# A change to a kernel

A Trainium2 kernel in Tile. Each change is traced through the code before it is run; then its result is given, and at the end why.

## The inputs

From the reference program:

~~~python
D_MODEL = 1024
BATCH = 1
SEQ = 512
DEPTH = 2
CHUNK = 64
RET_HEADS = 4
RET_DK = 128
RET_DV = 256
CA_HEADS = 8
CA_DH = 64
CA_LEFT_CHUNKS = 8
REL_CLIP = 256
DA_HEADS = 4
DA_DH = 64
Q_BLOCK = 128
FFN_HIDDEN = -(-8 * D_MODEL // (3 * 256)) * 256
ROPE_THETA = 10000.0
LN_EPS = 1e-5
NEG_INF = -1e30
DEEPNORM_ALPHA = (2.0 * DEPTH) ** 0.25
DEEPNORM_BETA = (8.0 * DEPTH) ** -0.25
N_BRANCHES = 3
RET_QK_W = RET_HEADS * RET_DK
RET_V_W = RET_HEADS * RET_DV
CA_W = CA_HEADS * CA_DH
DA_QK_W = 2 * DA_HEADS * DA_DH
DA_V_W = DA_HEADS * 2 * DA_DH
IN_WIDTHS = (RET_QK_W, RET_QK_W, RET_V_W, RET_V_W, CA_W, CA_W, CA_W, DA_QK_W, DA_QK_W, DA_V_W, N_BRANCHES * D_MODEL)
IN_IS_VALUE = (False, False, True, False, False, False, True, False, False, True, False)
IN_TOTAL = sum(IN_WIDTHS)
kernel_name = "hybrid_retention_chunkattn_diffattn_deepnorm"
~~~

The reference program's inputs, by name, type and shape:

~~~text
x: float32 [1, 512, 1024]
w_in: float32 [2, 1024, 9216]
ret_norm_g: float32 [2, 256]
ca_rel_bias: float32 [2, 8, 513]
da_lambda_q1: float32 [2, 64]
da_lambda_k1: float32 [2, 64]
da_lambda_q2: float32 [2, 64]
da_lambda_k2: float32 [2, 64]
da_norm_g: float32 [2, 128]
w_branch_a: float32 [2, 1024, 1024]
w_branch_b: float32 [2, 512, 1024]
w_branch_c: float32 [2, 512, 1024]
b_merge: float32 [2, 3072]
w_out: float32 [2, 1024, 1024]
ln1_g: float32 [2, 1024]
ln1_b: float32 [2, 1024]
w_ffn_in: float32 [2, 1024, 5632]
w_ffn_out: float32 [2, 2816, 1024]
ln2_g: float32 [2, 1024]
ln2_b: float32 [2, 1024]
~~~

## The kernel

This version passes the check below. Parts that the changes do not touch are left out, as marked.

~~~python
import functools
import math
from contextlib import ExitStack
import numpy as np
import concourse.bass as bass
import concourse.tile as tile
from concourse import mybir
from concourse._compat import with_exitstack
from concourse.masks import make_identity
F32 = mybir.dt.float32
F32R = mybir.dt.float32r
AF = mybir.ActivationFunctionType
ALU = mybir.AluOpType
P = 128
S = 512
D = 1024
NT = S // P
KT = D // P
DEPTH = 2
CHUNK = 64
RET_HEADS, RET_DK, RET_DV = 4, 128, 256
CA_HEADS, CA_DH = 8, 64
DA_HEADS, DA_DH = 4, 64
REL_CLIP = 256
FFN = 2816
FT = FFN // P
LN_EPS = 1e-5
NEG = -1e30
ALPHA = (2.0 * DEPTH) ** 0.25
ROPE_THETA = 10000.0
RQ, RK, RV, RG, CQ, CK, CV, DQ, DK, DV, GATE = (
# ... lines 32 to 38 stand in the diff
GROUPS = [(0, 4), (8, 4)]
REST = 16
@with_exitstack
def trunk(ctx, tc, x_in, xT_in, w_in, ret_norm_g, da_norm_g, lq1, lk1, lq2, lk2, w_a, w_b, w_c, b_merge, w_out,
          ln1_g, ln1_b, w_ffn_in, w_ffn_out, ln2_g, ln2_b, rel, rope_ret, rope_da, decay, out):
    nc = tc.nc
    ctx.enter_context(nc.allow_low_precision("float32 operands are carried exactly as pairs of float32r"))
    cpool = ctx.enter_context(tc.tile_pool(name="cpool", bufs=1))
    small = ctx.enter_context(tc.tile_pool(name="small", bufs=6))
    gp = ctx.enter_context(tc.tile_pool(name="gp", bufs=NSLOT))
    wst = ctx.enter_context(tc.tile_pool(name="wst", bufs=NSTAGE))
    wsp = ctx.enter_context(tc.tile_pool(name="wsp", bufs=AHEAD))
    psp = ctx.enter_context(tc.tile_pool(name="psp", bufs=8, space=bass.MemoryType.PSUM))
    dram = ctx.enter_context(tc.tile_pool(name="dram", bufs=1, space=bass.MemoryType.DRAM))
    ident = cpool.tile([P, P], F32, name="ident")
    make_identity(nc, ident)
    saved = [dram.tile([S, D], F32, name=f"saved{i}") for i in range(2 * DEPTH - 1)]
# ... lines 56 to 58 left out
    def g(dt=F32, name="g"):
        return gp.tile([P, 512], dt, tag="g", name=name)
    def f(ap):
        return ap.bitcast(F32)
    def bank(name="ps"):
        return psp.tile([P, 512], F32, tag="ps", name=name)
    class Pair:
        def __init__(self, name="pr"):
            self.hi = g(F32R, name + "h")
            self.lo = g(F32R, name + "l")
    class HalfPair:
        def __init__(self, name="pr"):
            t = g(F32R, name)
            self.hi, self.lo = t[:, :256], t[:, 256:]
    def triangle(name):
        return [Pair(name), Pair(name), HalfPair(name)]
    def part_hi(hi, src, scale=None):
# ... lines 76 to 79 left out
    def part_lo(lo, src, hi, scale=None):
# ... lines 81 to 84 left out
    def split(pr, src, cols=slice(None), scale=None):
        part_hi(pr.hi[:, cols], src, scale)
        part_lo(pr.lo[:, cols], src, pr.hi[:, cols], scale)
    def mm3(ps, lh, ll, rh, rl, start, stop, onto=False):
        nc.tensor.matmul(ps, lh, rh, start=start, stop=False, skip_group_check=onto)
        nc.tensor.matmul(ps, lh, rl, start=False, stop=False, skip_group_check=onto)
        nc.tensor.matmul(ps, ll, rh, start=False, stop=stop, skip_group_check=onto)
    class Wt:
        def __init__(self, pieces, nk, later=False):
            ncol = sum(ap.shape[1] for ap in pieces)
            n = nk * ncol
            st = wst.tile([P, 2048], F32, tag="st", name="st")[:, :n].rearrange("p (k c) -> p k c", k=nk)
            hi = wsp.tile([P, 2048], F32R, tag="wh", name="wh")[:, :n]
            lo = wsp.tile([P, 2048], F32R, tag="wl", name="wl")[:, :n]
# ... lines 99 to 107 left out
        def load(self, a, b):
            c0 = 0
            for ap in self.pieces:
                w = ap.shape[1]
                nc.sync.dma_start(self.st[:, a:b, c0:c0 + w], ap.rearrange("(k p) c -> p k c", p=P)[:, a:b])
                c0 += w
        def split(self, a, b):
            return [nc.scalar.copy(self.hi[:, a:b], self.st[:, a:b]),
                    nc.vector.tensor_sub(self.lo[:, a:b], self.st[:, a:b], f(self.hi[:, a:b]))]
    class Halves:
        def __init__(self, w, r0, kh, cols=(0, 512)):
            self.w, self.r0, self.kh, self.cols = w, r0, kh, cols
# ... lines 120 to 122 left out
        def load(self, i, j):
            t = wst.tile([P, 2048], F32, tag="st", name="st")[:, :512 * self.kh]
            t = t.rearrange("p (k c) -> p k c", k=self.kh)
            nc.sync.dma_start(t, self.src(i, j))
            return t
# ... lines 128 to 134 left out
        def g(self):
            return self.block(self.__dict__.pop("c"))
    class Chain(Halves):
# ... lines 138 to 141 left out
        def m1(self):
# ... lines 143 to 168 left out
        def early(self):
            self.first = self.load(0, 0)
# ... lines 171 to 216 left out
        def __init__(self, st, nk, later=False):
            n = 512 * nk
            self.nk, self.st = nk, st
            self.hi = wsp.tile([P, 2048], F32R, tag="wh", name="wh")[:, :n].rearrange("p (k c) -> p k c", k=nk)
            self.lo = wsp.tile([P, 2048], F32R, tag="wl", name="wl")[:, :n].rearrange("p (k c) -> p k c", k=nk)
            nc.scalar.copy(self.hi, st)
            if not later:
                self.low()
# ... lines 225 to 229 left out
        A, B = slice(0, 256), slice(256, 512)
        def __init__(self, p1=None, p2=None):
            self.use = {}
            if p1 is not None:
                self.put("m1", p1, self.A)
                self.put("m2", p2, self.A)
                self.put("h", p2, self.B)
        def put(self, name, pr, sl):
            self.use[name] = pr.hi[:, sl], pr.lo[:, sl]
        def left(self, t1, t2, scale=None):
# ... lines 240 to 247 left out
        def right(self, t1, t2, scale=None):
# ... lines 249 to 257 left out
        def __init__(self, a11, a21):
            self.a11, self.a21 = a11, a21
            self.each = [Quarters(), Quarters()]
        def put(self, name, pr):
            for i, q in enumerate(self.each):
                q.put(name, pr, slice(256 * i, 256 * i + 256))
        def part(self, name, src):
            pr = Pair("q" + name)
            split(pr, src)
            self.put(name, pr)
# ... lines 268 to 281 left out
        def rest(self):
            nc.vector.tensor_sub(self.a21, self.a11, self.a21)
            self.part("g", self.a21)
            self.part("h", self.a22)
    def product(acts, name, j, wt, ps=None):
        onto, sl = ps is not None, slice(P * j, P * j + P)
        ps = ps if onto else bank("pf")
        for k in range(wt.nk):
            hi, lo = acts[k].use[name]
            mm3(ps, hi[:, sl], lo[:, sl], wt.hi[:, k], wt.lo[:, k], k == 0 and not onto, k == wt.nk - 1, onto)
        return ps
    def proj_T(act, wt, c0, nk=KT, ps=None, half=None):
        ps = bank("pt") if ps is None else ps
        sl = slice(0, S) if half is None else slice(256 * half, 256 * half + 256)
        for k in range(nk):
            a = act[k]
            mm3(ps[:, sl], wt.hi[:, k, c0:c0 + P], wt.lo[:, k, c0:c0 + P], a.hi[:, sl], a.lo[:, sl],
                k == 0, k == nk - 1)
        return ps
# ... lines 301 to 310 left out
    A, B = slice(0, 64), slice(64, 128)
    class QK:
        def __init__(self):
            self.q = [g(F32R, "qs") for _ in range(2)]
            self.k = [g(F32R, "ks") for _ in range(2)]
            self.kl = [g(F32R, "kl") for _ in range(2)]
            nc.gpsimd.memset(f(self.kl[0][B]), 0.0)
            nc.gpsimd.memset(f(self.kl[1][A]), 0.0)
# ... lines 319 to 331 left out
    def softmax_num(qk, j, tb, E):
        sums = small.tile([P, NT], F32, tag="sums", name="sums")
        mx = small.tile([P, NT], F32, tag="mx", name="mx")
# ... lines 335 to 359 left out
        for hf in range(2):
# ... lines 361 to 363 left out
        for hf in range(2):
            nc.sync.dma_start(r[hf], src[:, 512 * hf:512 * hf + 512].to_broadcast([P, 512]))
        return r
    class Norm:
        def __init__(self, z, gcol, bcol, gam, bet, xT, dst, rows=None):
            self.__dict__.update(z=z, gcol=gcol, bcol=bcol, gam=gam, bet=bet, xT=xT, dst=dst, rows=rows)
            self.st = [small.tile([P, 4, 6], F32, tag="bn", name="bn") for _ in range(NT)]
            self.seen = [0] * NT
            self.banks = {}
# ... lines 373 to 412 left out
        def to_T(self, hf, ks=range(KT)):
            cols = slice(256 * hf, 256 * hf + 256)
            for k in ks:
                if self.xT[k] is None:
                    self.xT[k] = Pair("xT")
                src = self.banks[hf][k // 2][:, 256 * (k % 2):256 * (k % 2) + 256]
                if self.rows is None:
                    t = g(name="lnt")[:, :256]
                else:
                    if k not in self.rows:
                        self.rows[k] = g(name="xf")
                    t = self.rows[k][:, cols]
                nc.scalar.activation(t, src, AF.Identity, scale=self.gcol[:, k:k + 1], bias=self.bcol[:, k:k + 1])
                split(self.xT[k], t, cols=cols)
        def natural(self, t):
            for hf in range(2):
                z = self.z[t][hf]
                tc.keep_in_program_order(nc.vector.tensor_mul(z, z, self.gam[hf]))
                tc.keep_in_program_order(nc.vector.tensor_add(z, z, self.bet[hf]))
                nc.sync.dma_start(self.dst[P * t:P * t + P, 512 * hf:512 * hf + 512], z)
    items, behind = [], {}
# ... lines 434 to 441 stand in the diff
            for fn in pending.pop(0):
                fn()
    def run_items():
        ready, at = [], 0
        def fetch():
            nonlocal at
            specs, at = items[at][0], at + 1
            ready.append([])
            if at == 1:
                ready[-1] += first_blocks(*specs)
# ... lines 452 to 463 stand in the diff
            while pending:
                between()
    warm = bank("warm")
    for _ in range(16):
        nc.tensor.transpose(warm[:, :P], ident, ident)
    def first_blocks(*specs):
        wts = [Wt(*sp, later=True) for sp in specs]
        steps = [(0, 1), (1, 2), (2, 4), (4, 6), (6, 8)]
        assert steps[-1][1] == KT
        def load_x(k, eng):
            xfs[0][k] = g(name="xf")
            eng.dma_start(xfs[0][k], xT_in[P * k:P * k + P])
        load_x(0, nc.scalar)
        for a, b in steps:
            for i, wt in enumerate(wts[:2]):
# ... lines 479 to 485 stand in the diff
            tc.keep_in_program_order(cast(pr.hi, src))
            tc.keep_in_program_order(nc.vector.tensor_sub(pr.lo, src, f(pr.hi)))
        ready(0, nc.vector.tensor_copy)
        for a, b in steps:
            for i, wt in enumerate(wts[:2]):
                for ins in wt.split(a, b):
# ... lines 492 to 500 stand in the diff
    xqs = [{} for _ in range(DEPTH + 1)]
    hooks, opening, opening_fn = {}, {}, {}
    def quarters(l):
        xqs[l].update({k: Quarters(xTs[l][k], xTs[l][k + 4]) for k in range(4)})
    def layer(l):
        lambda_init = 0.8 - 0.6 * math.exp(-0.3 * l)
        xT, xf, xq = xTs[l], xfs[l], xqs[l]
        W = w_in[l]
        def wcols(c, n):
            return W[:, c:c + n]
        v = {}
        def negate_bias():
            t = small.tile([P, 96], F32, tag="nrel", name="nrel", bufs=1)
            nc.gpsimd.dma_start(t, rel.rearrange("l h (r c) -> (l h r) c", c=96))
            nc.vector.tensor_scalar_mul(t, t, -1.0)
            nc.gpsimd.dma_start(nrel, t)
        def vectors():
# ... lines 518 to 524 stand in the diff
                v[name] = slice(r0, r0 + n)
                r0 += n
            psc = bank("pcol")
            nc.tensor.transpose(psc[:, :64], rows, ident[:64, :64])
            colv = small.tile([P, 64], F32, tag="colv", name="colv", bufs=2)
# ... lines 530 to 538 stand in the diff
            v["lv"] = lv
        def lam():
            if l == 0:
                negate_bias()
            lv = v.pop("lv")
            lp = small.tile([P, 2, DA_DH], F32, tag="lp", name="lp", bufs=1)
            for j in range(2):
                tc.keep_in_program_order(nc.vector.tensor_mul(lp[:, j], lv[:, 2 * j], lv[:, 2 * j + 1]))
            ls = small.tile([P, 2], F32, tag="ls", name="ls", bufs=1)
            nc.vector.tensor_reduce(ls, lp, axis=mybir.AxisListType.X, op=ALU.add)
            le = small.tile([P, 2], F32, tag="le", name="le", bufs=1)
            nc.scalar.activation(le, ls, AF.Exp)
            nlam = small.tile([P, 1], F32, tag="nlam", name="nlam", bufs=2)
# ... lines 552 to 555 left out
        rq, rk, rv, rgt = {}, {}, {}, {}
        oa = [None] * 8
# ... lines 558 to 561 left out
        def rqk_done(dst, h, ps):
            r = rotary(ps, tabs["cr"], tabs["sr"], 64)
            dst[h] = Pair("rqk")
            split(dst[h], r)
        def u_rqk(dst, base, hp):
            def fn(wt):
                for j in range(2):
                    rqk_done(dst, 2 * hp + j, proj_T(xT, wt, P * j))
                    between()
            return [([wcols(base + 256 * hp, 256)], KT)], fn
        def u_first():
            def fn(*wts):
                if l == 0:
                    ret_tables()
                    banks = [[bank("pt") for _ in range(2)] for _ in range(2)]
                    for k in range(KT):
                        for w, b in zip(wts, banks):
                            for j in range(2):
                                a, c = xT[k], slice(P * j, P * j + P)
# ... lines 581 to 605 stand in the diff
                    for j in range(2):
                        t[name, j] = ps = product(acts, name, j, wt, t.pop((onto.get(name), j), None))
                        if name in ("x", "g"):
                            t["m1", j] = ps
                        use(j, ps)
                        between()
                return [getattr(hv, name)], fn
# ... lines 613 to 619 stand in the diff
                nc.vector.tensor_add(c, c, ps)
                left_done(j, c)
            def x(j, ps):
                c = t.pop(("c12", j))
                nc.vector.tensor_sub(c, c, ps)
                right_done(j, c)
            def gg(j, ps):
                c = t.pop(("c22", j))
# ... lines 628 to 633 stand in the diff
        def rv_done(hp, t, c):
            rv[hp, t] = Pair("rv")
            split(rv[hp, t], c)
        def rg_done(hp, t, c):
            s = g(name="rg")
            nc.scalar.activation(s, c, AF.Tanh, scale=0.5)
            nc.vector.scalar_tensor_tensor(s, s, 1.0, c, op0=ALU.add, op1=ALU.mult)
            rgt[hp, t] = s
        rp, rps, dhs = {}, {}, {}
        def s_dh(h):
            def fn():
                dhs[h] = g(name="dh")
                nc.sync.dma_start(dhs[h], decay[h])
            return fn
        def s_r1(h):
            def fn():
                dh = dhs.pop(h)
                rp[h] = triangle("rp")
                q, k = rq.pop(h), rk.pop(h)
# ... lines 653 to 665 left out
        def s_r2(h):
            def fn():
# ... lines 668 to 670 left out
                banks = []
# ... lines 672 to 690 left out
                for t2 in range(2):
                    o = g(name="ro")
                    for j in range(2):
                        sl = slice(256 * j, 256 * j + 256)
# ... lines 695 to 700 left out
        def s_r3(h):
            def fn():
                os_ = rps.pop(h)
                for d in range(2):
                    ps = bank("prt")
                    for nt in range(NT):
                        nc.tensor.transpose(ps[:, P * nt:P * nt + P],
                                            os_[nt // 2][:, 256 * (nt % 2) + P * d:256 * (nt % 2) + P * d + P], ident)
                    oa[2 * h + d] = Pair("oa")
                    split(oa[2 * h + d], ps, scale=v["rg"][:, d:d + 1])
            return fn
        def v_away(dst, wd):
            def done(t, c):
                for hf in range(2):
                    s = g(F32R, "vhl")
                    s3 = s.rearrange("p (h x) -> p h x", x=2 * wd)
                    src = c[:, 256 * hf:256 * hf + 256].rearrange("p (h x) -> p h x", x=wd)
                    part_hi(s3[:, :, 0:wd], src)
                    part_lo(s3[:, :, wd:2 * wd], src, s3[:, :, 0:wd])
# ... lines 720 to 730 stand in the diff
            return dst[mt, h // per], (h % per) * 2 * wd
        cv, cqk, cE, cP, ctb = {}, {}, {}, {}, {}
        ob = [None] * 4
        def u_cqk(p):
            def fn(wt):
                cqk[p] = QK()
                cqk[p].set_q(proj_T(xT, wt, 0), -CA_DH ** -0.5)
                between()
                cqk[p].set_k(proj_T(xT, wt, P))
            return [([wcols(CQ + P * p, P), wcols(CK + P * p, P)], KT)], fn
        def bias_table(h):
            ctb[h] = g(name="tb")
            r = 768 // 96 * (CA_HEADS * l + h)
            src = nrel[r:r + 1, 0:1]
            nc.sync.dma_start(ctb[h], bass.AP(src.tensor, src.offset, [[1, P], [1, 512]]))
        def s_c1(h):
# ... lines 747 to 763 left out
        def s_c2(h):
            def fn():
                cP[h] = triangle("cP")
                transpose_triangle(cE.pop(h), cP[h])
            return fn
        def s_c3(h):
            def fn():
                p, j = divmod(h, 2)
                if j == 0:
                    ob[p] = g(name="cot")
                o_ = ob[p]
                pT = cP.pop(h)
                ps = bank("pco")
                for mt in range(NT):
                    b, o = PACK[mt]
                    w = S - P * mt
                    vt, c = v_of(cv, mt, h, 64)
                    hi = (ps[:, P * mt:], vt[:, c:c + P], pT[b].hi[:, o:o + w])
                    lo = (ps[:64, P * mt:], vt[:, c:c + 64], pT[b].lo[:, o:o + w])
                    for x in ((hi, lo) if mt == 0 else (lo, hi)):
                        nc.tensor.matmul(*x, start=mt == 0 and x is hi, stop=mt == NT - 1 and x is hi)
# ... lines 785 to 792 stand in the diff
        oc = [None] * 4
        def u_dqk(h):
            def fn(wt):
                if "cd" not in tabs:
                    tabs["cd"], tabs["sd"], tabs["mask"] = g(name="cosd"), g(name="sind"), g(name="mask")
# ... lines 798 to 802 left out
                dqk[h].set_q(rotary(proj_T(xT, wt, 0), tabs["cd"], tabs["sd"], 32), -DA_DH ** -0.5)
                between()
                dqk[h].set_k(rotary(proj_T(xT, wt, P), tabs["cd"], tabs["sd"], 32))
            return [([wcols(DQ + P * h, P), wcols(DK + P * h, P)], KT)], fn
        def s_d0(h, j):
            def fn():
                e = [g(name="dE") for _ in range(3)]
                dE[h, j] = e, softmax_num(dqk[h], j, tabs["mask"], e)
                if j:
                    s_d1(h)()
            return fn
# ... lines 814 to 827 left out
        def s_d2(h):
            def fn():
                E, sums = dE.pop(h)
                dP[h] = triangle("dP"), sums
                transpose_triangle(E, dP[h][0])
            return fn
        def s_d3(h):
            def fn():
                pT, sums = dP.pop(h)
                ss = small.tile([P, NT], F32, tag="ss", name="ss")
                o_ = g(name="do")
# ... lines 839 to 855 left out
                for nt in range(NT):
                    sl = slice(P * nt, P * nt + P)
# ... lines 858 to 860 left out
                nc.vector.scalar_tensor_tensor(sums, sums, c2 * LN_EPS, sums, op0=ALU.mult, op1=ALU.mult)
                nc.vector.scalar_tensor_tensor(ss, ss, c2 / P, sums, op0=ALU.mult, op1=ALU.add)
                nc.gpsimd.tensor_tensor(rs, ss, mhalf, op=ALU.pow)
                for nt in range(NT):
                    sl = slice(P * nt, P * nt + P)
                    nc.vector.tensor_scalar_mul(o_[:, sl], o_[:, sl], rs[:, nt:nt + 1])
                dO[h] = o_
            return fn
        def s_d4(h):
            def fn():
                o_ = dO.pop(h)
                ps = bank("pdt")
                for nt in range(NT):
                    sl = slice(P * nt, P * nt + P)
                    nc.tensor.transpose(ps[:, sl], o_[:, sl], ident)
# ... lines 876 to 959 stand in the diff
        def load_res(x, src):
            x["z"] = [[g(name="z") for _ in range(2)] for _ in range(NT)]
            x["fresh"] = {(t, hf) for t in range(NT) for hf in range(2)}
            for t in range(NT):
                load_rows(x["z"][t], src[P * t:P * t + P])
        def plus(x, t, hf, ps, op, final=False, cols=slice(None), parts=()):
            z = x["z"][t][hf][:, cols]
            if (t, hf) in x["fresh"]:
                x["fresh"].remove((t, hf))
                nc.vector.scalar_tensor_tensor(z, z, ALPHA, ps, op0=ALU.mult, op1=op)
            else:
                nc.vector.tensor_tensor(z, z, ps, op=op)
            if final:
                x["n"].stats(t, hf, *parts)
        def rows_in():
            load_res(x1, x_in if l == 0 else saved[2 * l - 1])
            x1["n"] = Norm(x1["z"], v["g1"], v["b1"], None, None, x1T, saved[2 * l], x1f)
        def norm_rows():
            x1["n"].gam, x1["n"].bet = bcast_rows(ln1_g[l:l + 1]), bcast_rows(ln1_b[l:l + 1])
        def out_items():
            hv = Late(w_out[l], 0, 4)
            w = {}
            late = []
            def it(name, i, hf, op, last=False, whole=False):
                def fn(wt):
                    on = {"x": "m1", "g": "m1", "h": "m1", "v": "y"}.get(name, name)
                    for j in range(2):
                        t = 2 * i + j
                        ps = w[on, j] = product(mq, name, j, wt, w.pop((on, j), None))
                        add = functools.partial(plus, x1, t, hf, ps, op, last)
# ... lines 990 to 1008 left out
                        if name == "h" and j == 1:
                            with tc.issue_after(last_of(nc.vector)):
                                ffn_opening.second.low()
                            behind[proj["next"]] = [last_of(nc.vector)]
                        between()
                return [getattr(hv, name)], fn
            add, sub = ALU.add, ALU.subtract
            return {"c": hv.ahead_c, "a": hv.ahead_a, "m1": it("m1", 0, 0, add), "m2": it("m2", 0, 0, add, True),
                    "y": it("y", 1, 1, add), "x": it("x", 0, 1, sub, True, True), "v": it("v", 0, 1, add), "g": it("g", 1, 1, sub, True),
                    "h": it("h", 1, 0, add, True, True)}
        def s_turned(hf):
            def fn():
                for b in range(4):
                    x1["n"].transposes_of(hf, b)
                if hf == 0:
                    x1q.update({i: Quarters(x1T[i], x1T[i + 4]) for i in range(4)})
            return fn
        ffn_opening = Chain(w_ffn_in[l], 0, 4, (0, FFN))
        o = proj = out_items()
# ... lines 1028 to 1066 stand in the diff
            return ([w[:, P * i:P * i + P], w[:, FFN + P * i:FFN + P * i + P]], KT)
        last = l == DEPTH - 1
        x2 = {}
        def ffn_done(i, pg, pu):
            t = g(name="fth")
            nc.scalar.activation(t, pg, AF.Tanh, scale=0.5)
            nc.vector.scalar_tensor_tensor(t, t, 1.0, pg, op0=ALU.add, op1=ALU.mult)
            nc.vector.tensor_mul(t, t, pu)
            hid[i] = t
        nat, half = {}, {}
        def gate_half(pb, t, c):
            s = g(name="fth")
            nc.scalar.activation(s, c, AF.Tanh, scale=0.5)
            nc.vector.scalar_tensor_tensor(s, s, 1.0, c, op0=ALU.add, op1=ALU.mult)
# ... lines 1081 to 1087 left out
        def s_turn(pb, hf):
            def fn():
                rows = [nat.pop((pb, 2 * hf + j)) for j in range(2)]
# ... lines 1091 to 1101 left out
            def fn():
                pa, pc, k = 2 * gi, 2 * gi + 1, 8 * gi + 2 * fp
                tw = twins[gi, fp] = Twins(half.pop((pa, 0, fp)), half.pop((pa, 1, fp)))
                tw.ready(half.pop((pc, 0, fp)))
                hid[k], hid[k + 1] = tw.each
            return fn
        def s_differ(gi, fp):
            def fn():
                twins[gi, fp].difference(half.pop((2 * gi + 1, 1, fp)))
            return fn
        def s_sums(gi, fp):
            def fn():
                twins[gi, fp].sums()
            return fn
        def s_rest(gi, fp):
            def fn():
                twins.pop((gi, fp)).rest()
            return fn
        def s_hid(*ids):
            def fn():
                for i in ids:
                    t, hid[i] = hid[i], Pair("hid")
                    split(hid[i], t, scale=0.5)
            return fn
        def s_x1(*ks):
            def fn():
                for k in ks:
                    x1q[k].left(x1f[k], x1f[k + 4])
            return fn
        def s_x1r(*ks):
            def fn():
                for k in ks:
                    x1q[k].right(x1f.pop(k), x1f.pop(k + 4))
            return fn
        def s_natural(*ts):
            def fn():
                for t in ts:
                    x1["n"].natural(t)
            return fn
        def u_fin(pb, kind):
            hv = kind if pb == 0 else kind(w_ffn_in[l], 0, 4, (512 * pb, FFN + 512 * pb))
# ... lines 1143 to 1145 left out
            def fn(wt):
                pg = proj_T(x1T, wt, 0)
                between()
                pu = proj_T(x1T, wt, P)
                ffn_done(i, pg, pu)
            return [ffn_spec(i)], fn
        def fout_items(gi):
            r0, kh = GROUPS[gi]
            hv = Chain(w_ffn_out[l], r0, kh)
# ... lines 1155 to 1167 left out
            add, sub = ALU.add, ALU.subtract
            return {"c": hv.ahead_c, "m1": it("m1", (0, 0, add)), "y": it("y", (1, 1, add)), "x": it("x", (0, 1, sub)),
                    "m2": it("m2", (0, 0, add)), "v": it("v", (0, 1, add)), "g": it("g", (1, 1, sub)), "h": it("h", (1, 0, add))}
        def fout_rest():
            A, B = slice(0, 256), slice(256, 512)
            rk = FT - REST - 4
            b1, b3 = (([w_ffn_out[l][P * REST:P * REST + P * 4, 512 * hf:512 * hf + 512]], 4) for hf in range(2))
            b2 = ([w_ffn_out[l][P * REST + P * 4:P * FT, :]], rk)
            W, ahead = {}, {}
            def tile(t, hf, midway=None):
                at = [(W[("b1", "b3")[hf]], k, 0) for k in range(4)]
# ... lines 1179 to 1217 left out
                def fn():
                    W[name] = Wt(*spec)
                    return W[name]
# ... lines 1221 to 1261 left out
def kernel(**inputs):
# ... lines 1263 to 1278 left out
    for name in names:
        arrays[f"in_{name}"] = a[name]
        args.append(nc.dram_tensor(f"in_{name}", a[name].shape, mybir.dt.from_np(a[name].dtype),
                                   kind="ExternalInput").ap())
    args.append(nc.dram_tensor("out_0", (S, D), F32, kind="ExternalOutput").ap())
# ... lines 1284 to 1287 left out
~~~

## The check

Each version is built for the chip and then run in the instruction-level simulator with its race detector on. The run must end, and the outputs must be finite and agree with the reference within bounds. A version can fail by a data race, a semaphore race, a deadlock, NaN or inf, wrong values, a read of memory that it has not written, or a refusal by the build. The simulator fills memory that was never written with NaN and refuses most reads of bytes that still belong to an earlier tile. Tile gives a tile its slot at its first write; tiles of one tag take their slots in the order in which the code first writes them, while other ready work may be reordered; a deadlock over slots is found when the kernel is built.

## Change 1, to the kernel above

~~~diff
--- before.py
+++ after.py
@@ -32,7 +32,6 @@
     0, 512, 1024, 2048, 3072, 3584, 4096, 4608, 5120, 5632, 6144)
 PACK = {0: (0, 0), 1: (1, 0), 3: (1, 384), 2: (2, 0)}
 PACKW = [512, 512, 256]
-EARLY = [(0, 0), (0, 1), (0, 2), (0, 3), (2, 0)]
 NSLOT = 61
 AHEAD = 3
 NSTAGE = 4
@@ -434,8 +433,8 @@
     def last_of(engine, n=1):
         own = (i for i in reversed(nc.cur_bb.bb.instructions) if i.engine == engine.engine)
         return [next(own) for _ in range(n)][-1]
-    def item(specs, fn, *groups):
-        items.append((specs, fn, groups))
+    def item(specs, fn, *groups, held=0):
+        items.append((specs, fn, groups, held))
     pending = []
     def between():
         if pending:
@@ -452,12 +451,12 @@
                 return
             for sp in specs:
                 ready[-1].append(sp() if callable(sp) else Wt(*sp))
-        for i, (specs, fn, groups) in enumerate(items):
+        for i, (specs, fn, groups, held) in enumerate(items):
             with ExitStack() as after:
                 if fn in behind:
                     for ins in behind[fn]:
                         after.enter_context(tc.issue_after(ins))
-                while at <= i or (at < len(items) and sum(map(len, ready)) < AHEAD):
+                while at <= i or (at < len(items) and held + sum(map(len, ready)) < AHEAD):
                     fetch()
             pending.extend(groups)
             fn(*ready.pop(0))
@@ -479,7 +478,6 @@
                 wt.load(a, b)
                 if 0 < a + i < b:
                     load_x(a + i, nc.sync)
-        wts[2].load(0, KT)
         def ready(k, cast):
             src, pr = xfs[0][k], Pair("xT")
             xTs[0][k] = pr
@@ -492,9 +490,6 @@
                     tc.keep_in_program_order(ins)
                 if 0 < a + i < b:
                     ready(a + i, nc.scalar.copy)
-        for k in range(0, KT, KT // 2):
-            for ins in wts[2].split(k, k + KT // 2):
-                tc.keep_in_program_order(ins)
         return wts
     xTs = [[None] * KT for _ in range(DEPTH + 1)]
     xfs = [{} for _ in range(DEPTH + 1)]
@@ -518,7 +513,7 @@
             rows = small.tile([64, P], F32, tag="rows", name="rows", bufs=1)
             tc.keep_in_program_order(nc.gpsimd.memset(rows, 0.0))
             r0 = 0
-            for name, ap in (("bm", b_merge), ("rg", ret_norm_g), ("dg", da_norm_g), ("g1", ln1_g), ("b1", ln1_b),
+            for name, ap in (("rg", ret_norm_g), ("dg", da_norm_g), ("g1", ln1_g), ("b1", ln1_b),
                              ("g2", ln2_g), ("b2", ln2_b)):
                 n = ap.shape[1] // P
                 nc.gpsimd.dma_start(rows[r0:r0 + n], ap[l:l + 1].rearrange("o (r c) -> (o r) c", c=P))
@@ -530,9 +525,6 @@
             nc.scalar.copy(colv, psc[:, :64])
             for name in list(v):
                 v[name] = colv[:, v[name]]
-            hb = small.tile([P, 24], F32, tag="hb", name="hb", bufs=2)
-            nc.vector.tensor_scalar_mul(hb, v["bm"], 0.5)
-            v["hb"] = hb
             lv = small.tile([P, 4, DA_DH], F32, tag="lv", name="lv", bufs=1)
             for j, vec in enumerate((lq1, lk1, lq2, lk2)):
                 tc.keep_in_program_order(nc.gpsimd.dma_start(lv[:, j], vec[l:l + 1].to_broadcast([P, DA_DH])))
@@ -581,25 +573,18 @@
                                 mm3(b[j], w.hi[:, k, c], w.lo[:, k, c], a.hi, a.lo, k == 0, k == KT - 1)
                     quarters(0)
                 for i, w in enumerate(wts):
-                    if i == 2:
-                        vectors()
                     for j in range(2):
-                        ps = banks[i][j] if l == 0 and i < 2 else proj_T(xT, w, P * j)
-                        if i < 2:
-                            rqk_done((rq, rk)[i], j, ps)
-                        else:
-                            gate_done(0, j, ps)
+                        ps = banks[i][j] if l == 0 else proj_T(xT, w, P * j)
+                        rqk_done((rq, rk)[i], j, ps)
                         between()
-            return [([wcols(c, 256)], KT) for c in (RQ, RK, GATE)], fn
+            return [([wcols(c, 256)], KT) for c in (RQ, RK)], fn
         def s_q(k):
             def fn():
                 t1, t2 = xf.pop(k), xf.pop(k + 4)
                 xq[k].left(t1, t2)
-                if l == 0 and k == 3:
-                    behind[opening_fn[l]] = [last_of(nc.vector, 2)]
                 xq[k].right(t1, t2)
             return fn
-        def u_two(hv, acts, left_done, right_done):
+        def u_two(hv, acts, left_done, right_done, base=None):
             t, onto = {}, {"x": "m1", "g": "m1", "h": "m1", "v": "y"}
             def it(name, use):
                 def fn(wt):
@@ -613,7 +598,10 @@
             def copy(to):
                 def use(j, ps):
                     t[to, j] = g(name="t" + to)
-                    nc.scalar.copy(t[to, j], ps)
+                    if base:
+                        nc.vector.tensor_add(t[to, j], ps, base[to])
+                    else:
+                        nc.scalar.copy(t[to, j], ps)
                 return use
             def m2(j, ps):
                 c = t.pop(("c11", j))
@@ -628,6 +616,9 @@
                 nc.vector.tensor_sub(c, c, ps)
                 right_done(2 + j, c)
             def h(j, ps):
+                if base:
+                    c, ps = ps, g(name="th")
+                    nc.vector.tensor_add(ps, c, base["c11"])
                 left_done(2 + j, ps)
             use = {"m1": copy("c11"), "m2": m2, "y": copy("c22"), "v": copy("c12"), "x": x, "g": gg, "h": h}
             return {"c": hv.ahead_c, "a": getattr(hv, "ahead_a", None), **{k: it(k, fn) for k, fn in use.items()}}
@@ -720,11 +711,11 @@
                     dst[t, hf] = dram.tile([P, 512], F32, name=f"v{l}_{wd}_{t}_{hf}")
                     nc.sync.dma_start(dst[t, hf], f(s))
             return done
-        def v_back(dst):
-            def fn():
-                for k, away in list(dst.items()):
-                    dst[k] = g(F32R, "vhl")
-                    nc.sync.dma_start(f(dst[k]), away)
+        def v_back(dst, hf):
+            def fn():
+                for t in range(NT):
+                    away, dst[t, hf] = dst[t, hf], g(F32R, "vhl")
+                    nc.sync.dma_start(f(dst[t, hf]), away)
             return fn
         def v_of(dst, mt, h, wd):
             per = 256 // wd
@@ -785,8 +776,11 @@
                 t = g(name="cos")
                 nc.scalar.copy(t[:64], ps[64:128])
                 nc.vector.tensor_add(o_[64 * j:64 * j + 64], ps[:64], t[:64])
-                if j:
-                    ob[p] = Pair("ob")
+            return fn
+        def s_ob(*ps):
+            def fn():
+                for p in ps:
+                    o_, ob[p] = ob[p], Pair("ob")
                     split(ob[p], o_)
             return fn
         dv, dqk, dE, dP, dO = {}, {}, {}, {}, {}
@@ -876,84 +870,142 @@
                 oc[h] = Pair("oc")
                 split(oc[h], ps, scale=v["dg"][:, 0:1])
             return fn
-        th, acc = {}, {}
-        mq = {}
-        def tiles(br, i):
-            return (i, i + 4) if br == 2 else (2 * i, 2 * i + 1)
-        def cols_of(w, c, br, i):
-            return [w[:, c + P * d:c + P * d + P] for d in tiles(br, i)] if br == 2 else [w[:, c + 256 * i:c + 256 * i + 256]]
-        def gate_done(br, d, ps, away=True):
-            t = g(name="th")
-            nc.scalar.activation(t, ps, AF.Tanh, scale=0.5, bias=v["hb"][:, 8 * br + d:8 * br + d + 1])
-            th[br, d] = t
-            if away:
-                th[br, d] = dram.tile([P, 512], F32, name=f"th{l}_{br}_{d}")
-                nc.sync.dma_start(th[br, d], t)
-        def u_gate(br, i):
+        th, acc, rows = {}, {}, {}
+        def bias_row(br, hf):
+            c = D * br + 512 * hf
+            return b_merge[l:l + 1, c:c + 512].to_broadcast([P, 512])
+        def s_rows(br):
+            def fn():
+                for hf in range(2):
+                    rows[br, hf] = g(name="bm")
+                    nc.sync.dma_start(rows[br, hf], bias_row(br, hf))
+            return fn
+        def gate_done(br, hf, t, c):
+            nc.scalar.activation(c, c, AF.Tanh, scale=0.5)
+            th[br, t, hf] = dram.tile([P, 512], F32, name=f"th{l}_{br}_{t}_{hf}")
+            nc.sync.dma_start(th[br, t, hf], c)
+        class Rows:
+            def __init__(self, br):
+                self.br = br
+            def __getitem__(self, name):
+                return rows[self.br, int(name != "c11")]
+        def u_gates(kind, br):
+            hv = kind(W, 0, 4, (GATE + D * br, GATE + D * br + 512))
+            return u_two(hv, xq, functools.partial(gate_done, br, 0), functools.partial(gate_done, br, 1), Rows(br))
+        def strip(act, ks, wt, t, ps=None, stop=True):
+            start, sl = ps is None, slice(P * t, P * t + P)
+            ps = bank("pn") if start else ps
+            for i, k in enumerate(ks):
+                mm3(ps, act[k].hi[:, sl], act[k].lo[:, sl], wt.hi[:, i], wt.lo[:, i],
+                    start and i == 0, stop and i == len(ks) - 1)
+            return ps
+        def strips(act, w, hf, use):
+            W2, ps = {}, {}
+            def part(k, ts):
+                def fn(*wt):
+                    if wt:
+                        W2[k], = wt
+                    for t in ts:
+                        if k == 0:
+                            ps[t] = strip(act, range(0, 4), W2[0], t, stop=False)
+                        else:
+                            use(t, hf, strip(act, range(4, 8), W2[1], t, ps.pop(t)))
+                return fn
+            c = slice(512 * hf, 512 * hf + 512)
+            one, two = [([w[0:512, c]], 4)], [([w[512:1024, c]], 4)]
+            return [(one, part(0, (0, 1)), 0), (two, part(1, (0, 1)), 1), ([], part(0, (2, 3)), 2), ([], part(1, (2, 3)), 1)]
+        def gate_strips(hf):
+            def use(t, hf, ps):
+                c = g(name="th")
+                nc.vector.tensor_add(c, ps, rows[2, hf])
+                gate_done(2, hf, t, c)
+            return strips(xT, W[:, GATE + 2 * D:], hf, use)
+        def merge(br, t, hf, ps):
+            s = g(name="th")
+            nc.sync.dma_start(s, th.pop((br, t, hf)))
+            nc.vector.scalar_tensor_tensor(s, s, 1.0, ps, op0=ALU.add, op1=ALU.mult)
+            if (t, hf) in acc:
+                nc.vector.tensor_add(acc[t, hf], acc[t, hf], s)
+            else:
+                acc[t, hf] = s
+        def retention_strips(hf):
+            return strips(oa, w_a[l], hf, functools.partial(merge, 0))
+        def u_chunked(hf):
             def fn(wt):
-                for j, d in enumerate(tiles(br, i)):
-                    gate_done(br, d, proj_T(xT, wt, P * j), (br, i) in EARLY)
-                    between()
-            return [(cols_of(W, GATE + D * br, br, i), KT)], fn
-        def gates_in(br, i):
-            def fn():
-                for d in tiles(br, i):
-                    t = g(name="th")
-                    nc.sync.dma_start(t, th[br, d])
-                    th[br, d] = t
-            return fn
-        def u_branch(br, i):
-            w = (w_a, w_b, w_c)[br][l]
-            nk = w.shape[0] // P
-            def fn(wt):
-                act = (oa, ob, oc)[br]
-                for j, d in enumerate(tiles(br, i)):
-                    t = th.pop((br, d))
-                    if br == 0:
-                        away, t = t, g(name="th")
-                        nc.sync.dma_start(t, away)
-                    ps = proj_T(act, wt, P * j, nk=nk)
-                    nc.vector.scalar_tensor_tensor(t, t, 1.0, ps, op0=ALU.add, op1=ALU.mult)
-                    if br == 0:
-                        acc[d] = t
+                for t in range(NT):
+                    merge(1, t, hf, strip(ob, range(4), wt, t))
+                    if t % 2:
+                        between()
+            return [([w_b[l][:, 512 * hf:512 * hf + 512]], 4)], fn
+        def difference_strips(last):
+            W2, ps = {}, {}
+            def early(hf):
+                def fn(wt):
+                    W2[hf] = wt
+                    for t in (2, 3):
+                        ps[t, hf] = strip(oc, range(3), wt, t, stop=False)
+                        between()
+                    if hf:
+                        last()
+                        for h, t in ((0, 2), (0, 3), (1, 2), (1, 3)):
+                            b = ps.pop((t, h))
+                            sl = slice(P * t, P * t + P)
+                            mm3(b, oc[3].hi[:, sl], oc[3].lo[:, sl], W2[h].hi[:, 3], W2[h].lo[:, 3], False, True)
+                            merge(2, t, h, b)
+                return fn
+            def rest(hf):
+                def fn(*_):
+                    for t in (0, 1):
+                        merge(2, t, hf, strip(oc, range(4), W2[hf], t))
+                        between()
+                return fn
+            one, two = ([([w_c[l][:, 512 * hf:512 * hf + 512]], 4)] for hf in range(2))
+            return [(one, early(0), 0), (two, early(1), 1), ([], rest(0), 2), ([], rest(1), 1)]
+        mq, raw = {}, {}
+        A2, B2 = slice(0, 256), slice(256, 512)
+        def s_merged(half, *ks):
+            def fn():
+                for k in ks:
+                    ps = bank("pm")
+                    for hf in range(2):
+                        for j in range(2):
+                            o = 256 * hf + P * j
+                            nc.tensor.transpose(ps[:, o:o + P], acc[2 * half + j, hf][:, P * k:P * k + P], ident)
+                    r = raw[half, k] = g(name="mr")
+                    nc.scalar.activation(r, ps, AF.Copy, scale=0.5)
+                    pr = Pair("mp")
+                    if half:
+                        q = mq[k] = Quarters()
+                        y = raw["y", k] = g(name="my")
+                        nc.vector.tensor_sub(y[:, A2], r[:, A2], r[:, B2])
+                        split(pr, y[:, A2], cols=A2)
+                        split(pr, r[:, B2], cols=B2)
+                        q.put("y", pr, A2)
+                        q.put("h", pr, B2)
                     else:
-                        nc.vector.tensor_add(acc[d], acc[d], t)
-                    if br == 2 and j == 0:
-                        q = mq[d] = Quarters()
-                        pr = HalfPair("m1")
-                        split(pr, acc[d][:, q.A], scale=0.5)
-                        q.put("m1", pr, q.A)
-                    elif br == 2:
-                        pr = Pair("m2")
-                        split(pr, acc[d], scale=0.5)
-                        mq[d - 4].put("m2", pr, q.A)
-                        mq[d - 4].put("h", pr, q.B)
-                    between()
-            return [(cols_of(w, 0, br, i), nk)], fn
-        def s_mleft(k):
-            def fn():
-                mq[k].left(acc[k], acc[k + 4], 0.5)
-            return fn
-        def s_mright(k):
-            def fn():
-                mq[k].right(acc.pop(k), acc.pop(k + 4), 0.5)
-                if k == 2:
+                        split(pr, r)
+                        mq[k].put("m1", pr, A2)
+                        mq[k].put("m2", pr, B2)
+            return fn
+        def s_msums(*ks):
+            def fn():
+                for k in ks:
+                    a, b, y = raw.pop((0, k)), raw.pop((1, k)), raw.pop(("y", k))
+                    pr, gr = Pair("mx"), HalfPair("mg")
+                    nc.vector.tensor_sub(y[:, A2], y[:, A2], a[:, A2])
+                    nc.vector.tensor_add(y[:, B2], y[:, A2], a[:, B2])
+                    split(pr, y)
+                    mq[k].put("x", pr, A2)
+                    mq[k].put("v", pr, B2)
+                    nc.vector.tensor_sub(a[:, A2], a[:, A2], b[:, A2])
+                    split(gr, a[:, A2])
+                    mq[k].put("g", gr, A2)
+                if 2 in ks:
                     proj["high"] = last_of(nc.scalar)
-                if k == 3:
+                if 3 in ks:
                     for name in ("v", "x"):
                         behind[proj[name][1]] = [proj["high"], last_of(nc.vector)]
             return fn
-        def c(i):
-            return ([st(h) for st, h in ((s_c3, i - 2), (s_c1, i)) if 0 <= h < CA_HEADS],
-                    [s_c2(i - 1)] if 0 <= i - 1 < CA_HEADS else [])
-        def d(i):
-            h, j = divmod(i, 2)
-            if j == 0:
-                mid = [s_d4(h - 2)] if h >= 2 else []
-                mid += [s_d2(h - 1)] if h >= 1 else []
-            else:
-                mid = [s_d3(h - 1)] if h >= 1 else []
-            return mid, [s_d0(h, j)]
         x1 = {}
         x1T = [None] * KT
         x1f, x1q = {}, {}
@@ -1028,39 +1080,47 @@
         def u_rvg(hp):
             return u_two(Close(W, 0, 4, (RV + 512 * hp, RG + 512 * hp)), xq,
                          functools.partial(rv_done, hp), functools.partial(rg_done, hp))
-        opening[l] = (Early if l else Close)(W, 0, 4, (CV, DV))
+        opening[l] = Early(W, 0, 4, (CV, DV))
         w, p, q = u_two(opening[l], xq, v_away(cv, 64), v_away(dv, 128)), u_rvg(0), u_rvg(1)
+        ga, gb = u_gates(Early, 0), u_gates(Close, 1)
         opening_fn[l] = w["m1"][1]
         if l == 0:
-            start = [(u_first(),), (u_gate(0, 1), [s_q(0), s_q(1)], [s_q(2), w["a"]]), (u_gate(0, 2), [s_q(3)], [w["c"]]),
-                     (w["m1"],), (w["y"],), (w["v"],), (w["m2"], [lam])]
+            start = [(u_first(), [w["a"]], [s_rows(0)]), (w["m1"], [vectors, s_q(0)], [s_q(1)]), (w["m2"], [s_q(2)], [w["c"]]),
+                     (ga["m1"], [s_q(3)]), (ga["m2"], [lam])]
         else:
             turned, natural = ([functools.partial(fn, i) for i in range(4)] for fn in hooks[l])
             start = [(w["m1"], [ret_tables], turned[:2]), (w["m2"], turned[2:]),
-                     (u_first(), [natural[0]], [natural[1]], [natural[2]], [natural[3], w["a"]], [s_q(0)]),
-                     (u_gate(0, 1), [s_q(1)], [s_q(2)]), (u_gate(0, 2), [s_q(3)], [w["c"]]),
-                     (w["y"], [lam]), (w["v"],)]
-        for (specs, fn), *groups in start + [
-            (w["x"], [p["a"]]), (u_gate(0, 3),), (w["g"],), (w["h"], [p["c"]]),
-            (p["m1"], [s_dh(0)]), (p["y"], [], [s_r1(0)]), (p["v"], [s_dh(1)]), (p["m2"], [], [s_r1(1)]),
+                     (u_first(), [natural[0]], [natural[1]], [natural[2], s_rows(0)], [natural[3], w["a"]]),
+                     (ga["m1"], [vectors, s_q(0)], [s_q(1)]), (ga["m2"], [s_q(2), w["c"]], [s_q(3), lam])]
+        def quad(parts, *gaps):
+            return [((specs, fn), held, *g) for (specs, fn, held), g in zip(parts, gaps)]
+        a0 = quad(retention_strips(0), [[v_back(cv, 1), s_c3(2), s_c1(4)]], [[s_c2(3), s_c1(5)]], [[s_c2(5), s_c1(7)]], [[s_c3(5), s_c2(6)]])
+        a1 = quad(retention_strips(1), [[s_c3(6), s_c2(7)]], [[v_back(dv, 0), s_c3(7)]], [[s_d0(0, 1)]], [[]])
+        g1 = quad(gate_strips(1), [[s_d3(1)]], [[v_back(dv, 1), s_d0(2, 1)]], [[s_d3(2), s_d0(3, 1)]], [[rows_in]])
+        for entry in start + [
+            (w["y"], [ga["a"]]), (w["v"],), (w["x"],), (w["g"],), (ga["y"],), (w["h"], [ga["c"]]), (ga["v"], [gb["a"], s_rows(1)]),
+            (ga["x"],), (gb["m1"],), (ga["g"],), (gb["y"],), (ga["h"], [gb["c"]]), (gb["v"], [p["a"]]), (gb["m2"], [s_dh(0)]), (gb["x"],),
+            (p["m1"],), (gb["g"],), (p["y"],), (gb["h"], [p["c"]], [s_r1(0)]), (p["v"], [s_dh(1)]), (p["m2"], [], [s_r1(1)]),
             (p["x"], [q["a"]]), (u_rqk(rq, RQ, 1),), (p["g"], [q["c"]]), (p["h"],),
             (q["m1"], [], [s_r2(0)]), (q["y"], [s_r2(1)]), (u_rqk(rk, RK, 1), [], [s_r3(0)]),
             (q["v"], [s_dh(2)], [s_r3(1)]), (q["m2"], [], [s_r1(2)]), (q["x"], [s_dh(3)]), (u_cqk(0),), (q["g"], [], [s_r1(3)]), (q["h"],),
-            (u_gate(2, 0), [s_r2(2)], [s_r2(3), s_r3(2)]), (u_cqk(1), [s_r3(3)] + c(0)[0], c(0)[1]),
-            (u_branch(0, 0), c(1)[0] + [v_back(cv)], c(1)[1]), (u_branch(0, 1), *c(2)), (u_cqk(2), *c(3)),
-            (u_branch(0, 2), *c(4)), (u_cqk(3), *c(5)), (u_branch(0, 3), *c(6)),
-            (u_dqk(0), [s_c2(6), s_c3(5)], [s_c1(7)]), (u_gate(1, 0), [s_c3(6)], [s_c2(7)]),
-            (u_dqk(1), [v_back(dv), s_c3(7)] + d(0)[1]), (u_branch(1, 0), *d(1)),
-            (u_gate(1, 1), [], d(2)[1]), (u_branch(1, 1), [s_d2(0)], d(3)[1]), (u_dqk(2), [s_d3(0)]),
-            (u_gate(1, 2), *d(4)), (u_branch(1, 2), *d(5)), (u_dqk(3),),
-            (u_gate(1, 3), *d(6)), (u_branch(1, 3), *d(7)), (u_gate(2, 1), [gates_in(2, 0), s_d4(2)], [s_d2(3)]),
-            (u_gate(2, 2), [s_d3(3)], [rows_in, s_d4(3)]),
-            (u_branch(2, 0), [o["a"]], [s_mleft(0)]), (u_branch(2, 1), [], [s_mleft(1)]), (u_gate(2, 3), [s_mright(0)], [s_mright(1), o["c"]]),
-            (u_branch(2, 2),), (u_branch(2, 3), [], [s_mleft(2), s_mleft(3)]),
-            (o["m1"], [s_mright(2)]), (o["m2"], [s_mright(3)]), (o["y"],), (o["v"],), (o["x"], [norm_rows]),
+            (u_cqk(1), [s_r2(2)], [s_r2(3), s_r3(2)]),
+            *quad(gate_strips(0), [[s_rows(2), s_r3(3), s_c1(0)]], [[v_back(cv, 0), s_c1(1)]], [[s_c2(0)]], [[s_c3(0), s_c1(2)]]),
+            (u_cqk(2), [s_c2(1), s_c1(3)], [s_c3(1), s_c2(2)]),
+            a0[0], a0[1], (u_cqk(3), 2, [s_c3(3), s_c2(4)], [s_c3(4), s_c1(6)]), a0[2], a0[3],
+            a1[0], a1[1], (u_dqk(0), 2, [], [s_d0(0, 0)]), a1[2], a1[3],
+            (u_dqk(1), [s_d2(0), s_ob(0, 1)], [s_d0(1, 0), s_ob(2, 3)]), (u_chunked(0), [s_d3(0)], [s_d0(1, 1)]),
+            (u_dqk(2), [s_d4(0), s_d2(1)], [s_d0(2, 0)]), g1[0], g1[1],
+            (u_dqk(3), 2, [s_d4(1), s_d2(2)], [s_d0(3, 0)]), g1[2], g1[3],
+            (u_chunked(1), [s_d4(2), s_d2(3), o["a"]], [s_d3(3)]),
+            *quad(difference_strips(s_d4(3)), [], [[o["c"]]], [[], [s_merged(1, 0, 1)]], [[s_merged(1, 2, 3)]]),
+            (o["y"], [s_merged(0, 0, 1, 2, 3)]), (o["m1"], [s_msums(0)], [s_msums(1)]), (o["m2"], [s_msums(2)], [s_msums(3)]),
+            (o["v"],), (o["x"], [norm_rows]),
             (o["g"], [], [s_turned(0)]), (o["h"],),
         ]:
-            item(specs, fn, *groups)
+            (specs, fn), *groups = entry
+            held = groups.pop(0) if groups and isinstance(groups[0], int) else 0
+            item(specs, fn, *groups, held=held)
         hid = [None] * FT
         def ffn_spec(i):
             w = w_ffn_in[l]
~~~

### Trace

**1. Hunks, in order.**
- `EARLY` goes.
- `item` gains `held`, which enters the fetch test.
- `first_blocks` loses its third weight.
- `vectors` loses `bm` and `hb`.
- `u_first` loses the gate.
- `s_q` loses a `behind` edge.
- `u_two` gains `base`.
- `v_back` works per half.
- The pair split of `ob` moves to `s_ob`.
- Gates and branches become natural-layout strips: `th` in DRAM, `acc` keyed (t, hf), and `rows` bias tiles of tag g.
- `s_merged` and `s_msums` build the operands of the output projection.
- `opening[l]` is always `Early`, and the item list is rewritten.

**2. `held` and the three weight slots.** Tags wh and wl have `AHEAD = 3` buffers. Could a fourth weight be written while three are kept?
- At `a0[0]`, `ready` holds a0[0], a0[1] and cqk(3), which is three.
- At a0[1] the count is held 1 + 2.
- At cqk(3) it is 2 + 1.
- At a0[2] it is held 2 plus two empty specs plus a1[0], which is three, and cqk(3) is finished by then.
- At a0[3] W2[0] is finished, so a1[1] may take its slot.

In the difference quad the first item fetches o["y"]. The counts are then 3, 1+2, 2+1, and 1+1 plus o["m1"]. No fourth live weight appears.

**3. Parsing.** `isinstance(groups[0], int)` strips `held`. `quad` yields `((specs, fn), held, *g)`, and every call passes four gap lists. `part(k, ts)` takes `*wt`, and `rest` takes `*_`, so empty specs call correctly. `if base:` on a `Rows` object, which has no `__len__`, is true.

**4. First item.** `first_blocks` gets two specs and returns two weights. `banks[i][j]` exists for i = 0, 1, and all four are consumed by `rqk_done`. The loads of x still follow `steps` for `wts[:2]`. Nothing reads `wts[2]` any more.

**5. Vectors.** Who still reads `v["hb"]` or `v["bm"]`? The old `gate_done` did, and it is replaced. Row offsets shrink and slices are recomputed from `r0`. `vectors` runs in w["m1"]'s first group at layer 0 and in ga["m1"]'s at layer 1. `lam` follows in ga["m2"]'s groups, so `v.pop("lv")` finds its key. `v["rg"]` is first needed at `s_r3(0)`, later.

**6. Bias in `u_two`.** `c11` takes rows[br, 0]; `c12` and `c22` take rows[br, 1]. m2 adds onto c11, x subtracts from c12, and g subtracts from c22, so the bias enters once each. For h, a fresh tile receives bank + rows[br, 0]. `gate_done(br, hf, t, c)` is reached as `left_done(j, c)` and `left_done(2 + j, ps)`, and the argument order fits. tanh(0.5·(c + b)) equals the former scale and half bias. `s_rows(0)` precedes ga["m1"], `s_rows(1)` in ga["v"] precedes gb["m1"], and `s_rows(2)` runs in the group of gate_strips(0)[0], before part 1 reads rows[2, 0]. The adds have one PSUM and one SBUF input, which is legal on VectorE.

**7. Activations for the quarters.** w["m1"] needs only the constructor entries. `s_q(0..3)` all finish before w["y"] in both layers, so y, v, x and g of w, ga, gb, p and q find their names.

**8. PSUM banks.** Do interleaved products overflow eight? Each chain keeps two m1 banks, plus two y banks until v. At w["y"]: w m1, ga m1 and w y make 6. At ga["y"]: w m1, ga m1 and ga y make 6. At gb["y"] and p["y"] it is again 6. m2 at four held makes 6. `strips` keep two banks over a group, and the difference strips keep four plus one for `s_d4(3)`. The two products are in separate banks, so by the Trainium skill's PSUM page one group's start flag cannot clear the other's bits.

**9. Chunk heads.** c1(4) follows u_cqk(2). c1(6) is in u_cqk(3)'s second group, which runs after `set_k`, because only one `between()` sits inside. v_back(cv, 0) precedes c3(0). v_back(cv, 1) in a0[0] precedes c3(4). Order 0 to 7 of c1, c2 and c3 is complete. `s_ob(0, 1)` and `s_ob(2, 3)` run in u_dqk(1), before u_chunked(0).

**10. Difference heads.** d0(h, 0) always sits in u_dqk(h)'s second group. d2, d3 and d4 of 0 to 2 appear in order. v_back(dv, 0) precedes d3(0), and v_back(dv, 1) precedes d3(2). oc[0..2] exist at `early`. `last()` makes oc[3] before `oc[3].hi` is read, and `wt.hi[:, 3]` closes each group.

**11. `th` and `acc`.** Merge 0 pops what ga stored, merge 1 what gb stored, and merge 2 what gate_strips stored. g1[3] ends before `difference_strips`. DRAM tiles order store before load. acc[t, hf] starts in retention and is only added to afterwards.

**12. Slots of tag g, 61.** Two tight places are c1(5) and cqk(3).
- Before E of head 5: xT 16, oa 16, cv 8, E4 3, cP3 5, ob 2, rows 2, acc 2 = 54.
- QK(2) adds 3 if its tiles belong to one head each (the `kl[0][B]` and `kl[1][A]` memsets suggest this; the rest is left out). Counting one table, that adds 1, and E5 adds 3, giving 61.
- At cqk(3) before its group, without any table: 54 + E5 3 + four tiles of QK(3) = 61. c3(3) then frees nine before new ones are made.

At dqk(0) the sum is about 59 to 60. This is extremely tight but fits under that reading; the left-out lines decide.

**13. `s_merged` geometry.** Transposes place tokens 256·half + 128·j of model block k + 4·hf at column 256·hf + 128·j. So r[:, A2] is block k and r[:, B2] is block k + 4. With half 0 they are m1 and m2. With half 1, y = A21 − A22 and h = A22. Then x = y − A11, v = x + A12 and g = A11 − A21. `Twins.rest` forms the same g and h, and its method name `difference` matches y; `left` and `right` are left out. Scale 0.5 is applied once. s_merged(1, ·) runs once acc[2, 3] are complete. s_merged(0, ·) runs in o["y"], after `rest`. y's right half is written before it is split.

**14. Weight blocks, riskiest use.** At w["h"], `ready` holds w["h"], ga["v"] and ga["x"], so ga's x block is fetched before `ga["c"]` runs. Does x need `c`? The only printed consumer is `g`, which pops it. ga["g"] is fetched after w["h"], at ga["v"]. The body of x is left out. Likewise `Early` at layer 0 has no printed call to `early()`; whether m1 needs `first` is not shown. Neither is a demonstrated fault.

**15. `behind`.** `proj["high"]` is set in s_msums(2) before s_msums(3) reads it, and o["v"] comes next. The dropped layer 0 edge only shaped scheduling.

**16. Weighing.** No printed line breaks a data flow. The remaining risks are a slot deadlock at c1(5), and a build error from a block prepared too late. The riskiest new access is difference `early(1)` reading oc[3], closed by `last()` just before it. The forecast is that the version passes.

Verdict before the run: it passes the check (chance of passing: 70 in 100).

### Result

The version passed the check. It also gave the right result on a Trainium2 chip.

## Why change 1 passed

A near version deadlocked:

~~~text
DeadlockException: Deadlock detected!
Tile rot_3760 (needed by I-3761, InstTensorTensor from kernel.py::306) is waiting for a slot of tag 'g' of pool 'gp' (bufs=61); all of that tag's slots are held by cosd_3527, dE_3689, dE_3690, dE_3691, kl_3726, kl_3727, mask_3529, oah_1977, oah_1986, oah_2029, oah_2038, oah_2523, oah_2532, oah_2580, oah_2589, oal_1978, oal_1987, oal_2030, oal_2039, oal_2524, oal_2533, oal_2581, oal_2590, obh_2997, obh_3253, obh_3491, obh_3685, obl_2998, obl_3254, obl_3492, obl_3686, sind_3528, sw_3755, th_3293, th_3308, th_3461, th_3476, vhl_3657, vhl_3659, vhl_3661, vhl_3663, vhl_3665, vhl_3667, vhl_3669, vhl [cut]
[cut]
~~~

From that version to this one (the hunks that bear on the fault; 7 others are left out):

~~~diff
--- before.py
+++ after.py
@@ -713,9 +712,9 @@
                     nc.sync.dma_start(dst[t, hf], f(s))
             return done
-        def v_back(dst):
-            def fn():
-                for k, away in list(dst.items()):
-                    dst[k] = g(F32R, "vhl")
-                    nc.sync.dma_start(f(dst[k]), away)
+        def v_back(dst, hf):
+            def fn():
+                for t in range(NT):
+                    away, dst[t, hf] = dst[t, hf], g(F32R, "vhl")
+                    nc.sync.dma_start(f(dst[t, hf]), away)
             return fn
         def v_of(dst, mt, h, wd):
@@ -778,6 +777,9 @@
                 nc.scalar.copy(t[:64], ps[64:128])
                 nc.vector.tensor_add(o_[64 * j:64 * j + 64], ps[:64], t[:64])
-                if j:
-                    ob[p] = Pair("ob")
+            return fn
+        def s_ob(*ps):
+            def fn():
+                for p in ps:
+                    o_, ob[p] = ob[p], Pair("ob")
                     split(ob[p], o_)
             return fn
@@ -1086,4 +1095,7 @@
         def quad(parts, *gaps):
             return [((specs, fn), held, *g) for (specs, fn, held), g in zip(parts, gaps)]
+        a0 = quad(retention_strips(0), [[v_back(cv, 1), s_c3(2), s_c1(4)]], [[s_c2(3), s_c1(5)]], [[s_c2(5), s_c1(7)]], [[s_c3(5), s_c2(6)]])
+        a1 = quad(retention_strips(1), [[s_c3(6), s_c2(7)]], [[v_back(dv, 0), s_c3(7)]], [[s_d0(0, 1)]], [[]])
+        g1 = quad(gate_strips(1), [[s_d3(1)]], [[v_back(dv, 1), s_d0(2, 1)]], [[s_d3(2), s_d0(3, 1)]], [[rows_in]])
         for entry in start + [
             (w["y"], [ga["a"]]), (w["v"],), (w["x"],), (w["g"],), (ga["y"],), (w["h"], [ga["c"]]), (ga["v"], [gb["a"], s_rows(1)]),
@@ -1094,15 +1106,13 @@
             (q["v"], [s_dh(2)], [s_r3(1)]), (q["m2"], [], [s_r1(2)]), (q["x"], [s_dh(3)]), (u_cqk(0),), (q["g"], [], [s_r1(3)]), (q["h"],),
             (u_cqk(1), [s_r2(2)], [s_r2(3), s_r3(2)]),
-            *quad(gate_strips(0), [[s_r3(3), s_c1(0)]], [[v_back(cv), s_c1(1)]], [[s_c2(0)]], [[s_c3(0), s_c1(2)]]),
+            *quad(gate_strips(0), [[s_rows(2), s_r3(3), s_c1(0)]], [[v_back(cv, 0), s_c1(1)]], [[s_c2(0)]], [[s_c3(0), s_c1(2)]]),
             (u_cqk(2), [s_c2(1), s_c1(3)], [s_c3(1), s_c2(2)]),
-            (u_cqk(3), [s_c3(2), s_c1(4)], [s_c2(3), s_c1(5)]),
-            *quad(retention_strips(0), [[s_c3(3), s_c2(4)]], [[s_c3(4), s_c1(6)]], [[s_c2(5), s_c1(7)]], [[s_c3(5), s_c2(6)]]),
-            (u_dqk(0), [s_c3(6), s_c2(7)], [v_back(dv), s_c3(7), s_d0(0, 0)]), (u_dqk(1), [s_d0(0, 1)], []),
-            *quad(retention_strips(1), [[s_d2(0), s_d0(1, 0)]], [[s_d0(1, 1)]], [[s_d3(0)]], [[s_d2(1)]]),
-            (u_dqk(2), [s_d4(0)], [s_d0(2, 0)]), (u_chunked(0), [s_d3(1), s_d0(2, 1)], []),
-            (u_dqk(3), [s_d4(1), s_d2(2)], [s_d0(3, 0)]),
-            *quad(gate_strips(1), [[s_d3(2), s_d0(3, 1)]], [[rows_in]], [[s_d4(2), s_d2(3)]], [[]]),
-            (u_chunked(1), [s_d3(3), o["a"]], [s_d4(3)]),
-            *quad(difference_strips(), [], [[o["c"]]], [[], [s_merged(1, 0, 1)]], [[s_merged(1, 2, 3)]]),
+            a0[0], a0[1], (u_cqk(3), 2, [s_c3(3), s_c2(4)], [s_c3(4), s_c1(6)]), a0[2], a0[3],
+            a1[0], a1[1], (u_dqk(0), 2, [], [s_d0(0, 0)]), a1[2], a1[3],
+            (u_dqk(1), [s_d2(0), s_ob(0, 1)], [s_d0(1, 0), s_ob(2, 3)]), (u_chunked(0), [s_d3(0)], [s_d0(1, 1)]),
+            (u_dqk(2), [s_d4(0), s_d2(1)], [s_d0(2, 0)]), g1[0], g1[1],
+            (u_dqk(3), 2, [s_d4(1), s_d2(2)], [s_d0(3, 0)]), g1[2], g1[3],
+            (u_chunked(1), [s_d4(2), s_d2(3), o["a"]], [s_d3(3)]),
+            *quad(difference_strips(s_d4(3)), [], [[o["c"]]], [[], [s_merged(1, 0, 1)]], [[s_merged(1, 2, 3)]]),
             (o["y"], [s_merged(0, 0, 1, 2, 3)]), (o["m1"], [s_msums(0)], [s_msums(1)]), (o["m2"], [s_msums(2)], [s_msums(3)]),
             (o["v"],), (o["x"], [norm_rows]),
~~~

The easiest break is the 61 slots of tag g. Tile gives a slot at first write, and first writes within a tag follow code order. A tile whose last reader must itself wait, directly or through work that needs a later tile of the tag, cannot free a slot for a `rot` that comes earlier.

The near version ran u_dqk(0) and u_dqk(1) before `retention_strips(1)`. All sixteen oa tiles were still held. `v_back(dv)` restored every half at once, and s_c3 had already split ob into eight pair tiles. The message shows exactly that: sixteen `oah`/`oal`, eight `obh`/`obl` and at least eight `vhl` names, next to three `dE`, two `kl` and the tables. `rot_3760` then finds no slot, likely in u_dqk(1)'s rotary.

Here `a1[0], a1[1], (u_dqk(0), 2, [], [s_d0(0, 0)]), a1[2], a1[3]` finishes the readers of oa before u_dqk(1). `v_back(dv, 0)` brings four tiles, and ob stays four single tiles until `s_ob`. At u_dqk(0), before its E: xT 16, oa 16, ob 4, vhl 4, acc 6, rows 1 (`rows[2, 0]` had its last reader in `gate_strips(0)`), tables 3 and QK 6 make 56. With E it is 59, short-lived temporaries aside (not run as a count).

The slot rule comes from the checker's description and the message. The cut list does not pin every holder.

The trace in hindsight. The forecast was right. Step 12 decided it. Its "rows 2" is false: `rows[2, 0]` is last read in `gate_strips(0)`, so only `rows[2, 1]` is live there. Its sum of 54 recounts to 53, and u_dqk(0) to 59; its sums of 61 stand, since it also left out one table tile each time (at c1(5) the tables of heads 5 and 6 are both live, and at cqk(3) that of head 6 is). It never counted u_dqk(1), likely where the near version stopped.

Step 14 is false in "ga["g"] is fetched after w["h"], at ga["v"]". At ga["v"] the third weight fetched is gb["m1"], since the list reads ga["v"], ga["x"], gb["m1"], ga["g"]. ga["g"] is fetched at ga["x"], still after `ga["c"]`, so nothing changes.

Step 12's share of QK tiles per head, and step 14's doubts over x and `early()`, rested on left-out lines. The pass settles that no slot deadlock and no block prepared too late occurs.

To carry over. When a reordered schedule shares one fixed-size tag, add up the live tiles at every item that opens new ones, from first write to last reader, and check which long-lived group has been fully read before it. Restoring spilled tiles by half and delaying pair splits are part of that sum.
